# A change to a kernel

A Trainium2 kernel in raw Bass. Each change is traced through the code before it is run; then its result is given, and at the end why.

## The inputs

From the reference program:

~~~python
D_MODEL = 1024
BATCH = 1
SEQ = 256
DEPTH = 2
GRID_W = 64
HEAD_DIM = 64
A_Q_HEADS = 8
A_KV_HEADS = 2
A_GROUP = A_Q_HEADS // A_KV_HEADS
B_HEADS = 4
B_V_DIM = 2 * HEAD_DIM
A_WIDTH = A_Q_HEADS * HEAD_DIM
B_WIDTH = B_HEADS * B_V_DIM
A_Q_COLS = A_Q_HEADS * HEAD_DIM
A_KV_COLS = A_KV_HEADS * HEAD_DIM
B_QK_COLS = 2 * B_HEADS * HEAD_DIM
B_V_COLS = B_HEADS * B_V_DIM
IN_COLS = A_Q_COLS + 2 * A_KV_COLS + 2 * B_QK_COLS + B_V_COLS
N_BRANCH = 2
D_FF = 2816
Q_BLOCK = 128
ROPE_THETA = 10000.0
ROPE_AXIS_DIM = HEAD_DIM // 2
N_ADA = 9
EPS = 1e-6
CTX_LEN = 256
MIX_HALF = D_MODEL // 2
RET_HEADS = 4
RET_DV = MIX_HALF // RET_HEADS
RET_DK = RET_DV // 2
RET_DECAY_BASE = 5
GLA_HEADS = 4
GLA_DV = MIX_HALF // GLA_HEADS
GLA_DK = GLA_DV // 2
GLA_GATE_RANK = 16
GLA_GATE_TAU = 16.0
SCAN_CHUNK = 64
RET_QK = RET_HEADS * RET_DK
RET_V = RET_HEADS * RET_DV
GLA_QK = GLA_HEADS * GLA_DK
GLA_V = GLA_HEADS * GLA_DV
ATT_HEAD_DIM = 64
ATT_Q_HEADS = D_MODEL // ATT_HEAD_DIM
def setup_inputs(seed=0):
    out = dict(first_inputs(seed))
    for name, value in second_inputs(seed + 1).items():
        if name != "x":
            out[name + "_2"] = value
    return out
def setup_inputs(seed=0):
    import zlib
    import numpy as np
    out = dict(_drawn_inputs(seed))
    spreads = {}
    factors = {'ada_b': 4.479,
     'norm_g': 7.278,
     'qk_g': 8.0,
     'lam_p': 8.0,
     'subln_g': 8.0,
     'b_gate': 24.742,
     'final_g': 2.777,
     'ev_gla_gk_b_2': 8.0,
     'ev_gla_norm_g_2': 91.068,
     'od_sink_2': 34.157,
     'ev_ret_theta_2': 6.468}
    for name, (base, spread) in spreads.items():
        noise = np.random.default_rng([zlib.crc32(name.encode()), seed]).standard_normal(out[name].shape)
        drawn = base * np.exp(spread * noise) if base else spread * noise
        out[name] = __import__('jax').numpy.asarray(drawn.astype(out[name].dtype))
    for name, factor in factors.items():
        out[name] = (out[name] * factor).astype(out[name].dtype)
    return out
~~~

## The kernel

This version passes the check below. Parts that the changes do not touch are left out, as marked.

~~~python
from contextlib import ExitStack
import numpy as np
import concourse.bass as bass
from concourse import mybir
F32 = mybir.dt.float32
F32R = mybir.dt.float32r
ALU = mybir.AluOpType
ACT = mybir.ActivationFunctionType
AX_X = mybir.AxisListType.X
P = 128
T = 256
D = 1024
# ... lines 13 to 71 left out
        self.sem, self.name, self.book, self.count = sem, name, book, 0
# ... lines 73 to 80 left out
    def at(self, key):
        if self.book["known"]:
            return self.book[self.name, key]
        return 1
def program(nc, A, out_ap, book):
    ctx = ExitStack()
    with ctx:
# ... lines 88 to 112 left out
        R = ctx.enter_context(nc.psum_tensor("R", [P, 4, 512], F32))
        Y = ctx.enter_context(nc.psum_tensor("Y", [P, 4, 512], F32))
# ... lines 115 to 122 left out
        def part(at, blocks, width=T):
# ... lines 124 to 175 left out
        MODS = {
            "start": ([ada(0, 0), ada(0, 1)], []),
            "F0": ([ada(0, 2)], [ada(0, v) for v in range(3, 8)]),
# ... lines 179 to 199 left out
        PHASES = [("F0", 33), ("in0", 9), ("gate0", 8), ("out0", 8), ("F1", 33),
# ... lines 201 to 209 left out
        for name in ("F0", "F1", "F2", "F3", "Mc", "M0", "M1"):
            pair0[name] = n
            n += 11 if name[0] == "F" else 16
        ff0 = {name: i for i, name in enumerate(("F0", "F1", "F2", "F3", "Mc", "M0", "M1"))}
# ... lines 214 to 216 left out
        mod_step = sem("mod_step")
# ... lines 218 to 225 left out
        lrw_landed = signal("lrw_landed")
        out_landed = sem("out_landed")
        pe_out = signal("pe_out")
        act_out = signal("act_out")
        dve_out = signal("dve_out")
        x_split = signal("x_split")
        drained = signal("drained")
        drained_v = signal("drained_v")
        act_chain, dve_chain, pe_chain = sem("act_chain"), sem("dve_chain"), sem("pe_chain")
        START = 1
        hidp = hid[:].rearrange("p s f t -> p (s f) t")
        words = lambda ap: ap.rearrange("p b t -> p (b t)")
        rstd = hid[:, 2, 1, :]
        EVEN = {
            "proj": part(0, 24), "vtok": part(24, 8),
            "lrw": words(part(32, 1)).rearrange("p (k n) -> p k n", k=8),
            "gkw": arena[0:16, 33 * 256:35 * 256].rearrange("p (a n) -> p a n", a=2),
            "gkb": arena[0:1, 35 * 256:37 * 256].rearrange("p (a n) -> p a n", a=2),
            "eb": words(part(32, 1)), "ei": words(part(33, 1)),
            "kt": [part(34 + i, 2, P) for i in range(2)],
            "la": words(part(37, 4)).rearrange("p (d t f) -> p d t f", d=2, t=2),
            "fin": words(part(41, 4)).rearrange("p (u e) -> p u e", u=8),
            "ke": [words(part(45 + i, 1)) for i in range(2)],
            "sm": [words(hidp[:, 2 * i:2 * i + 2, :]) for i in range(2)],
            "sq": words(hidp[:, 4:6, :]), "lr": hidp[0:16, 4:6, :],
            "sp": [words(part(4 + 2 * i, 2)).rearrange("p (c e) -> p c e", c=4) for i in range(2)],
            "qd": [words(part(16 + i, 1)) for i in range(2)],
            "ki": [words(part(18 + i, 1)) for i in range(2)],
        }
        ODD = {
            "q": part(0, 8), "k": part(8, 2, 512), "v": part(12, 2, 512), "kdup": part(16, 4, 512),
            "vtok": part(24, 4), "p": [part(28 + 4 * i, 2, 512) for i in range(2)],
            "pt": [part(36 + 4 * i, 4) for i in range(2)],
        }
        one_block = lambda at: part(at, 1)[:, 0, :]
        beside_even = (part(24, 8), one_block(45), one_block(46), Y[:, 2, 0:T], Y[:, 3, 0:T])
        beside_mlp = (part(0, 8), one_block(8), one_block(9), R[:, 1, 0:T], R[:, 1, T:2 * T])
        STATS = {"n6": beside_even, "lc0": beside_even, "lx0": beside_mlp, "lc1": beside_mlp,
                 "n0": (part(24, 8), rstd, hid[:, 2, 0, :], None, R[:, 0, 0:T]),
                 "lx2": (nraw[:], one_block(8), one_block(9), R[:, 1, 0:T], R[:, 0, 0:T]),
                 "lx1": (part(24, 8), one_block(32), one_block(33), Y[:, 2, 0:T], Y[:, 3, 0:T])}
        alone = (nraw[:], rstd, hid[:, 2, 0, :], R[:, 1, 0:T], R[:, 0, 0:T])
        stats_of = lambda key: STATS.get(key, alone)
        EVEN_ORDER = (0, 1, 2, 3, 4, 5, 6, 7, 10, 11, 8, 9)
        MLP_LN = {"Mc": ("lx0", resx), "M0": ("lc1", resc)}
        EVEN_LN = {"c": ("n6", resx), "x": ("lc0", resc)}
        block = ctx.enter_context(nc.Block())
        @block.sync
        def _(sp):
            sp.wait_ge(dve_out.sem, dve_out.at("rows_clear0"))
            for g, o, k, c0, w, src in rows:
                sp.dma_start(arena[o:o + k, g * P + c0:g * P + c0 + w], src).then_inc(param_landed, 16)
            small = arena[0:1, 1024:1024 + 16 + 8 + 512]
            sp.dma_start(small[:, 0:16], A["od_sink_2"]).then_inc(param_landed, 16)
            sp.dma_start(small[:, 16:24], A["ev_ret_theta_2"].rearrange("a b c -> a (b c)")).then_inc(param_landed, 16)
            sp.dma_start(small[:, 24:536], A["lam_p"].rearrange("a b c -> (a b c)").rearrange("(a c) -> a c", a=1)).then_inc(param_landed, 16)
            def load(n, src, i=0, shape=(8, 256)):
                if n >= RING or not isinstance(i, int):
                    sp.wait_ge(lo_done, START + n - RING + 1 + 6 * i)
                dst = stage[:, n % RING, :].rearrange("p (a b) -> p a b", a=shape[0])
                sp.dma_start(dst, src).then_inc(chunk_landed[n % RING], 16)
            def cols(w, j, width=256):
                return w.rearrange("(k p) n -> p k n", p=P)[:, :, bass.ds(j * width, width)]
            def down_rows(w, j):
                return w.rearrange("(j f p) n -> j p f n", f=2, p=P)[bass.ds(j, 1), :, :, :] \
                        .rearrange("a p f n -> p (a f) n")
            def table_load(which, after):
                sp.wait_ge(*after)
                a = BASE_W + which * TABLE_W
                sp.dma_start(table[:], A["const"][:, a:a + TABLE_W]).then_inc(table_landed.sem, table_landed.dma(which))
            def ffn(name, l, i):
                n = first[name]
                g, u, d = A["ffn_wg"][l, i], A["ffn_wu"][l, i], A["ffn_wd"][l, i]
                load(n, cols(g, 0))
                load(n + 1, cols(u, 0))
                with sp.Fori(0, BODIES) as b:
                    for j in range(2):
                        load(n + 2 + 3 * j, cols(g, 2 * b + (1 + j)), b)
                        load(n + 3 + 3 * j, cols(u, 2 * b + (1 + j)), b)
                        load(n + 4 + 3 * j, down_rows(d, 2 * b + j), b, (2, 1024))
                load(n + 32, down_rows(d, 10), 0, (2, 1024))
            def mlp(name, l):
                n = first[name]
                w1, w2 = A["mlp_w1_2"][l], A["mlp_w2_2"][l]
                load(n, cols(w1, 0))
                with sp.Fori(0, BODIES) as b:
                    for j in range(3):
                        load(n + 1 + 2 * j, cols(w1, 3 * b + (1 + j)), b)
                        load(n + 2 + 2 * j, down_rows(w2, 3 * b + j), b, (2, 1024))
                load(n + 31, down_rows(w2, 15), 0, (2, 1024))
            def linear(name, w, k, at=0, first_chunk=0):
                for c in range(first_chunk, k):
                    load(first[name] + c, cols(w, at + c))
            def mixer(l):
                linear(f"in{l}", A["w_in"][l], 9)
                linear(f"gate{l}", A["w_gate"][l], 8)
                n = first[f"out{l}"]
                for c in range(2):
                    load(n + c, cols(A["w_ba"][l], c, 512), 0, (4, 512))
                for c in range(2):
                    load(n + 2 + c, cols(A["w_bb"][l], c, 512), 0, (4, 512))
                for c in range(4):
                    load(n + 4 + c, cols(A["w_o"][l], c))
            def even_small(which):
                sp.wait_ge(dve_out.sem, dve_out.at(("even_free", which)))
                e = EVEN
                key = lrw_landed
                sp.dma_start(e["lrw"], A["ev_w_in_2"][0].rearrange("(k p) n -> p k n", p=P)[:, :, 3072:3104]).then_inc(key.sem, key.dma((which, 0)))
                sp.dma_start(e["gkw"], A["ev_gla_gk_w_2"][0].rearrange("a r n -> r a n")).then_inc(key.sem, key.dma((which, 1)))
                sp.dma_start(e["gkb"], A["ev_gla_gk_b_2"].rearrange("a b n -> a (b n)")).then_inc(key.sem, key.dma((which, 2)))
            sp.wait_ge(mod_step, 6)
            ffn("F0", 0, 0)
            table_load(0, (param_landed, 16))
            mixer(0)
            ffn("F1", 0, 1)
            ffn("F2", 1, 0)
            mixer(1)
            ffn("F3", 1, 1)
            table_load(1, (dve_out.sem, dve_out.at("table_free")))
            ev = A["ev_w_in_2"][0]
            for c in range(12):
                if c == RING:
                    even_small("c")
                load(first["evc"] + c, cols(ev, EVEN_ORDER[c]))
            linear("evoc", A["ev_w_out_2"][0], 4)
            even_small("x")
            for c in range(12):
                load(first["evx"] + c, cols(ev, EVEN_ORDER[c]))
            linear("evox", A["ev_w_out_2"][0], 4)
            mlp("Mc", 0)
            mlp("M0", 0)
            linear("odc", A["od_w_qkv_2"][0], 2, 4)
            linear("odx", A["od_w_qkv_2"][0], 6)
            linear("odo", A["od_w_out_2"][0], 4)
            mlp("M1", 1)
            for a in range(2):
                sp.wait_ge(act_out.sem, act_out.at(("out", a)))
                sp.dma_start(out_ap[0, a * P:(a + 1) * P, :], words(part(4 * a, 4))).then_inc(out_landed, 16)
            sp.wait_ge(out_landed, 32)
        @block.gpsimd
        def _(pool):
            def mod_load(m, w, l, v, i=0):
                for q in range(4):
                    c = 4 * m + q
                    if c >= 2:
                        pool.wait_ge(mod_step, 2 * (c - 1) + 8 * i)
                    src = w[l].rearrange("(k p) n -> p k n", p=P)[:, 2 * q:2 * q + 2, bass.ds(v * 1024, 1024)]
                    pool.dma_start(modw[:, c % 2, :].rearrange("p (a b) -> p a b", a=2), src).then_inc(mod_landed[c % 2], 16)
# ... lines 374 to 382 left out
        def _(pe):
# ... lines 384 to 409 left out
            def keep_warm(bank, count):
                for _ in range(count):
                    mm(bank, zero.to_broadcast([P, P]), zero.to_broadcast([P, 512]), start=True, stop=True)
# ... lines 413 to 419 left out
            def down_chunk(n, slot, i, opens, ends=None):
                pe.wait_ge(lo_done, START + n + 1 + 6 * i)
                for d in range(8):
# ... lines 423 to 428 left out
                    if ends in MODS and d == 5:
                        turn_mod(ends, mod_first[ends] + len(MODS[ends][0]) + len(MODS[ends][1]) - 1)
                last.then_inc(chunk_used, 1)
            def ffn(name):
# ... lines 433 to 449 left out
                with pe.Fori(0, BODIES) as b:
                    for j in range(2):
                        up_gate(1 + j, n + 2 + 3 * j, b)
                        up(1 + j, n + 3 + 3 * j, b)
                        if j == 0:
                            turn_mod(name, m, b)
# ... lines 456 to 461 left out
            def mlp(name):
# ... lines 463 to 468 left out
                    up_chunk(n, R[:, 0, :], i)
                def down(j, n, i=0):
                    pe.wait_ge(hidden_ready, START + pr + j + 1 + 3 * i)
                    down_chunk(n, j % 3, i, False, name if j == 15 else None)
                up(0, n)
                if name in MLP_LN:
                    mean_sums(*MLP_LN[name])
                zero_y()
                if name in MLP_LN:
                    column_sums(MLP_LN[name][0])
                m = mod_first[name] + len(MODS[name][0]) - 1 if name in MODS else None
                with pe.Fori(0, BODIES) as b:
                    for j in range(3):
                        up(1 + j, n + 1 + 2 * j, b)
                        if j == 0 and m is not None:
                            turn_mod(name, m, b)
                        down(j, n + 2 + 2 * j, b)
                down(15, n + 31)
            def turn_mod(phase, m, i=0, banks=None):
                banks = R[:, 2:4, :] if banks is None else banks
                pe.wait_ge(mod_step, 8 * (m + 1) + 8 * i)
                if m > 0:
                    pe.wait_ge(mod_taken, m + i)
                for k in range(KB):
                    last = nc.tensor.transpose(banks[:, k // 4, (k % 4) * P:(k % 4 + 1) * P], macc_of(phase, m)[:, k * P:(k + 1) * P], ident)
                last.then_inc(mod_turned, 1)
            def column_sums(key):
                src, _, _, _, out = stats_of(key)
                if key == "n6":
                    pe.wait_ge(dve_out.sem, dve_out.at((key, "res", 3)))
                if key in ("lx0", "lc1"):
                    pe.wait_ge(dve_out.sem, dve_out.at((key, "centered", 3)))
                for h in range(4):
                    pe.wait_ge(act_out.sem, act_out.at((key, "sq", h)))
                    for k in range(2 * h, 2 * h + 2):
                        last = mm(out, ones, src[:, k, :], start=k == 0, stop=k == 7, skip_group_check=True)
                last.then_inc(pe_out.sem, pe_out.next((key, "sum")))
            def mean_sums(key, src):
                if key in ("lc0", "lx1"):
                    pe.wait_ge(dve_out.sem, dve_out.at((key, "res", 3)))
                for k in range(8):
                    if k % 2 == 0:
                        pe.wait_ge(dve_out.sem, dve_out.at((key, "res", k // 2)))
                    last = mm(stats_of(key)[3], ones, src[:, k, :], start=k == 0, stop=k == 7, skip_group_check=True)
                last.then_inc(pe_out.sem, pe_out.next((key, "mean")))
            def rms_stat(key):
                column_sums(key)
                if key != "n0":
                    keep_warm(R[:, 1, :], 22)
            def ln_stat(key, res):
                mean_sums(key, res)
                column_sums(key)
                if key != "lx3":
                    keep_warm(R[:, 2, :], 36)
            def transpose(out, src, n=P):
                return nc.tensor.transpose(out, src, ident[0:n, 0:n])
            nparam = 16 * (len(rows) + 4)
            pe.wait_ge(param_landed, nparam)
            pe.wait_ge(dve_out.sem, dve_out.at("rows_clear0"))
            for g in range(groups):
                last = transpose(R[:, 0, g * P:(g + 1) * P], arena[:, g * P:(g + 1) * P])
            last.then_inc(pe_out.sem, pe_out.next("params"))
            for s, (src, res) in enumerate(((arena[:, 2048:4096], resx), (nraw[:].rearrange("p b t -> p (b t)"), resc))):
                v = src.rearrange("p (a d) -> p a d", a=2)
                pe.wait_ge(x_landed, 16 * (s + 1))
                for k in range(KB):
                    for a in range(2):
                        last = transpose(Y[:, k // 2, (k % 2) * T + a * P:(k % 2) * T + (a + 1) * P],
                                         v[:, a, k * P:(k + 1) * P])
                last.then_inc(pe_out.sem, pe_out.next(("turned", s)))
                if s == 0:
# ... lines 540 to 551 stand in the diff
                proj = part(0, 18)
                first_chunk(n, R[:, 0, :], ("in", l))
                qk_banks = ((0, 2, Y[:, 0, :]), (2, 2, Y[:, 1, :]), (4, 1, R[:, 3, 0:T]))
                for c in range(9):
                    if c >= 3:
                        pe.wait_ge(drained.sem, drained.at(("in", l, c - 3)))
                    if c:
                        up_chunk(n + c, R[:, c % 3, :])
                    if c == 3:
                        for g, (a, w, bank) in enumerate(qk_banks):
                            pe.wait_ge(act_out.sem, act_out.at(("hsq", l, g)))
                            mm(bank, K("blk"), words(part(18, 5)[:, a:a + w, :]), start=True, stop=True) \
                                .then_inc(pe_out.sem, pe_out.next(("hsum", l, g)))
                    if c == 4:
                        turn_mod(f"in{l}", mod_first[f"in{l}"], banks=Y[:, 2:4, :])
                    if c == 5:
                        for g, (a, w, bank) in enumerate(qk_banks):
                            pe.wait_ge(dve_out.sem, dve_out.at(("normed", l, g)))
                            mm(bank, K("rot"), words(proj[:, a:a + w, :]), start=True, stop=True) \
                                .then_inc(pe_out.sem, pe_out.next(("rot", l, g)))
                    if c == 7:
                        pe.wait_ge(dve_out.sem, dve_out.at(("roped", l, 2)))
                        for e, sel in enumerate(("sel_even", "sel_odd")):
                            last = mm(R[:, 3, e * T:(e + 1) * T], K(sel), proj[:, 4, :], start=True, stop=True)
                        last.then_inc(pe_out.sem, pe_out.next(("kdup", l)))
                pe.wait_ge(drained.sem, drained.at(("in", l, 8)))
                pe.wait_ge(act_out.sem, act_out.at(("kdup", l)))
                for t in range(2):
                    transpose(R[:, 3, t * P:(t + 1) * P], proj[:, 5, t * P:(t + 1) * P])
                last = None
                for t in range(2):
                    for h in range(4):
                        last = transpose(R[:, t, h * P:(h + 1) * P], proj[:, 14 + h, t * P:(t + 1) * P])
                last.then_inc(pe_out.sem, pe_out.next(("vtok", l)))
                kdup = part(34, 2)
                vtok_a = part(36, 2, P)
                vtok_d = part(37, 2, 512)
                turned = nraw[:].rearrange("p b t -> p (b t)")
                pt_a = turned[:, 0:1024].rearrange("p (h k q) -> p h k q", h=2, k=2)
                pt_d = turned[:, 1024:1536].rearrange("p (k q) -> p k q", k=2)
                prob = lambda s: (part(41, 2), hid[:, 0, :, :]) if s % 2 == 0 else (hid[:, 1, :, :], hid[:, 2, :, :])
                def scores(s):
                    hp, qt = s // 2, s % 2
                    if s >= 2:
                        pe.wait_ge(act_out.sem, act_out.at(("exp", l, s - 2)))
                    for h in range(2):
                        q = proj[64 * h:64 * h + 64, hp, qt * P:(qt + 1) * P]
                        kv = (2 * hp + h) // 4
                        last = mm(R[:, 2 + s % 2, h * T:(h + 1) * T], q, kdup[64 * h:64 * h + 64, kv, :], start=True, stop=True)
                        if h == 0:
                            fence(last)
                    last.then_inc(pe_out.sem, pe_out.next(("sa", l, s)))
                    for m in range(2):
                        f = m * 4 + hp
                        r = 64 * (f % 2)
                        last = mm(Y[:, s % 2, m * T:(m + 1) * T], proj[r:r + 64, 6 + f // 2, qt * P:(qt + 1) * P],
                                  proj[r:r + 64, 10 + f // 2, :], start=True, stop=True)
                    last.then_inc(pe_out.sem, pe_out.next(("sd", l, s)))
                def turn(s):
                    pa, pd = prob(s)
                    pe.wait_ge(dve_out.sem, dve_out.at(("prob", l, s)))
                    if s >= 1:
                        pe.wait_ge(drained.sem, drained.at(("pt", l, s - 1)))
                    for h in range(2):
                        for k in range(2):
                            last = transpose(Y[:, 2, (2 * h + k) * P:(2 * h + k + 1) * P], pa[:, h, k * P:(k + 1) * P])
                    for k in range(2):
                        last = transpose(Y[:, 3, k * P:(k + 1) * P], pd[:, 0, k * P:(k + 1) * P])
                    last.then_inc(pe_out.sem, pe_out.next(("pt", l, s)))
                def values(hp):
                    pe.wait_ge(drained.sem, drained.at(("pt", l, 2 * hp + 1)))
                    if hp >= 1:
# ... lines 624 to 635 left out
                for s in range(8):
                    scores(s)
                    if s == 0:
                        pe.wait_ge(act_out.sem, act_out.at(("vtok", l)))
# ... lines 640 to 644 left out
                    if s == 0:
                        turn_mod(f"in{l}", mod_first[f"in{l}"] + 1, banks=Y[:, 2:4, :])
# ... lines 647 to 653 left out
                for c in range(4):
# ... lines 655 to 669 left out
                    if c == 0:
                        pe.wait_ge(act_out.sem, act_out.at(("osq", l)))
# ... lines 672 to 678 left out
            def even(which):
                e = EVEN
                proj, vtok = e["proj"], e["vtok"]
                E = EVEN
# ... lines 683 to 689 left out
                for c in range(12):
# ... lines 691 to 705 left out
                    if which == "x" and c in (5, 10):
                        turn_mod("evx", mod_first["evx"] + c // 10, banks=Y[:, 2:4, :])
                    if c == 2:
                        pe.wait_ge(act_out.sem, act_out.at(("lr", which)))
# ... lines 710 to 719 left out
                pe.wait_ge(act_out.sem, act_out.at(("la", which)))
# ... lines 721 to 727 left out
                keep_warm(R[:, 0, :], 6)
                def head_out(u):
                    return Y[:, 2 + (u // 2) % 2, :]
                def decays(u):
                    kind, blk, d = u // 4, (u // 2) % 2, u % 2
                    if kind == 1:
                        pe.wait_ge(dve_out.sem, dve_out.at(("la", which)))
                        if u >= 5:
                            pe.wait_ge(act_out.sem, act_out.at(("ee", which, u - 1)))
# ... lines 737 to 759 left out
                def states(u):
                    kind, blk, b = u // 4, (u // 2) % 2, u % 2
                    pe.wait_ge(drained.sem, drained.at(("ke", which, u)))
                    if u == 0:
                        pe.wait_ge(act_out.sem, act_out.at(("vt", which)))
# ... lines 765 to 777 left out
                def outputs(u):
# ... lines 779 to 789 left out
                    for h in range(2):
                        if h == 1:
                            fence(last)
                        for c in range(4):
                            last = mm(o[:, h * T + 64 * c:h * T + 64 * (c + 1)],
                                      E["sp"][b][64 * h:64 * h + 64, c, :],
# ... lines 796 to 798 left out
                def norm_sums(p):
                    pe.wait_ge(act_out.sem, act_out.at(("osq", which, p)))
                    mm(Y[:, p % 2, :], ones, E["sq"], start=True, stop=True) \
                        .then_inc(pe_out.sem, pe_out.next(("osum", which, p)))
                for u in range(8):
# ... lines 804 to 806 left out
                    if u < 3:
                        keep_warm(R[:, 0, :], 3)
# ... lines 809 to 811 left out
                    if u < 3:
                        keep_warm(R[:, 0, :], 3)
# ... lines 814 to 816 left out
                keep_warm(R[:, 0, :], 6)
                n = first["evo" + which]
                pe.wait_ge(act_out.sem, act_out.at(("orstd", which, 2)))
                first_chunk(n, Y[:, 0, :], ("evo", which), lambda: (norm_sums(3), keep_warm(R[:, 0, :], 16)))
                for c in range(1, 4):
                    up_chunk(n + c, Y[:, c, :])
            def odd():
# ... lines 824 to 829 left out
                keep_warm(R[:, 3, :], 36)
# ... lines 831 to 854 left out
                pe.wait_ge(act_out.sem, act_out.at("odvt"))
# ... lines 856 to 858 left out
                pe.wait_ge(act_out.sem, act_out.at("odkdup"))
                def scores(h):
                    r = 64 * (h % 2)
                    if h >= 2:
                        pe.wait_ge(act_out.sem, act_out.at(("odexp", h - 2)))
# ... lines 864 to 900 left out
            ffn("F0")
# ... lines 902 to 919 left out
            for k in range(KB):
                if k % 2 == 0:
                    pe.wait_ge(act_out.sem, act_out.at(("final", "n", k // 2)))
# ... lines 923 to 926 left out
        def _(act):
# ... lines 928 to 933 left out
            def done(ins, key):
                ins.then_inc(act_out.sem, act_out.next(key))
            def conv(n, i=0):
                if isinstance(i, int) and n + 6 * i >= NCH:
                    return
                s = n % RING
                act.wait_ge(chunk_landed[s], 16 * (n // RING + 1) + 32 * i)
                if n >= RING:
                    act.wait_ge(chunk_used, n - RING + 1 + 6 * i)
                nc.scalar.copy(whi[:, s, :], stage[:, s, :]).then_inc(hi_done, 1)
# ... lines 944 to 994 left out
            def squares(key, src, ready):
                nc.scalar.preload_act_table_set(LN_EXP)
                for h in range(4):
                    if key == "n0":
                        act.wait_ge(act_out.sem, act_out.at(("turned", 0)))
# ... lines 1000 to 1037 left out
            for s, res in enumerate((resx, resc)):
                act.wait_ge(pe_out.sem, pe_out.at(("turned", s)))
                done(nc.scalar.copy(res[:].rearrange("p b t -> p (b t)").rearrange("p (b t) -> p b t", b=4), Y[:]), ("turned", s))
# ... lines 1041 to 1051 left out
            def mixer(l):
# ... lines 1053 to 1077 left out
                turned = nraw[:].rearrange("p b t -> p (b t)")
                pt_a = turned[:, 0:1024].rearrange("p (h k q) -> p (h k) q", h=2, k=2)
                pt_d = turned[:, 1024:1536].rearrange("p (k q) -> p k q", k=2)
# ... lines 1081 to 1141 left out
            def even(which):
                E = EVEN
# ... lines 1144 to 1275 left out
            rms("n0", "F0", 0, 0)
            ffn("F0")
# ... lines 1278 to 1312 left out
        def _(dve):
# ... lines 1314 to 1323 left out
            def conv(n, i=0):
                if isinstance(i, int) and n + 6 * i >= NCH:
                    return
                s = n % RING
                dve.wait_ge(hi_done, n + 1 + 6 * i)
                v.tensor_tensor(wlo[:, s, :], stage[:, s, :], whi[:, s, :].bitcast(F32), ALU.subtract).then_inc(lo_done, 1)
            def mod_step_op(phase, m, which, t, i=0):
# ... lines 1331 to 1336 left out
                if t == 0:
                    if m > 1:
                        dve.wait_ge(mod_turned, m + i)
                    v.tensor_scalar(acc, w, cc, None, ALU.mult).then_inc(mod_step, 1)
                else:
                    dve.wait_ge(mod_step, 8 * m + t + 8 * i)
                    v.scalar_tensor_tensor(out=acc, in0=w, scalar=cc, in1=acc, op0=ALU.mult, op1=ALU.add).then_inc(mod_step, 1)
            def mod_single(phase, q, lo, hi):
                for t in range(lo, hi):
                    mod_step_op(phase, mod_first[phase] + q, MODS[phase][0][q][3], t)
# ... lines 1347 to 1350 left out
            def take_mod(m, i=0, banks=None):
                banks = R[:, 2:4, :] if banks is None else banks
                dve.wait_ge(mod_turned, m + 1 + i)
                dst = mcol[:, 8 * m:8 * m + 8] if isinstance(i, int) else mcol[:, bass.ds(8 * i + 8 * m, 8)]
                v.tensor_reduce(dst, banks.rearrange("p a (k n) -> p (a k) n", k=4), AX_X, ALU.add).then_inc(mod_taken, 1)
# ... lines 1356 to 1378 left out
            def ffn(name):
# ... lines 1380 to 1382 left out
                mod_single(name, 0, 0, 4)
# ... lines 1384 to 1386 left out
                mod_single(name, 0, 4, 8)
                with dve.Fori(0, BODIES) as b:
                    for j in range(2):
# ... lines 1390 to 1395 left out
                        if j == 0:
                            take_mod(m, b)
# ... lines 1398 to 1405 left out
            def mlp(name):
# ... lines 1407 to 1412 left out
                if name in MODS:
                    mod_single(name, 0, 6, 8)
# ... lines 1415 to 1419 left out
                def body(b):
                    for j in range(3):
# ... lines 1422 to 1424 left out
                        if name in MODS and j == 0:
                            take_mod(mod_first[name], b)
# ... lines 1427 to 1446 left out
            def ff_residual(name, key, res, gain, chunks):
                for b in range(4):
# ... lines 1449 to 1453 left out
                    if b == 1 and name in MODS:
                        take_mod(mod_first[name] + BODIES)
                        mod_bias(name, BODIES)
            def out_residual(key, n, res, gain, next_split=None, mods=None):
                for b in range(4):
# ... lines 1459 to 1462 left out
                    elif mods is not None:
                        mod_single(mods, 0, 2 * b, 2 * b + 2)
# ... lines 1465 to 1473 left out
            def split_lo(key, src=None, at=0, blocks=KB, q=0):
                src = nraw if src is None else src
                for h in range(blocks // 2):
                    dve.wait_ge(act_out.sem, act_out.at((key, "xhi", q + h)))
# ... lines 1478 to 1485 left out
            def take_root(key, eps):
                dve.wait_ge(act_out.sem, act_out.at((key, "rstd")))
# ... lines 1488 to 1497 left out
                link(v.scalar_tensor_tensor(out=ec("scale"), in0=mc(("ada", l, 3 * i + 1), 0, 8), scalar=1.0,
                                            in1=pc("norm_g", 24 * l + 8 * i, 8), op0=ALU.add, op1=ALU.mult))
                take_root(key, 1e-6)
                normal_split(key, target, resx, lambda k: mc(("ada", l, 3 * i), k))
            def normal_split(key, target, res, shift):
                rs = stats_of(key)[1]
                def normal(q):
                    for k in (2 * q, 2 * q + 1):
                        last = v.scalar_tensor_tensor(out=nraw[:, k, :], in0=res[:, k, :], scalar=ec("scale", k, 1), in1=rs,
                                                      op0=ALU.mult, op1=ALU.mult)
                    done(last, (target, "n", q))
                def lo(q):
                    dve.wait_ge(act_out.sem, act_out.at((target, "xhi", q)))
                    for k in (2 * q, 2 * q + 1):
                        last = v.scalar_tensor_tensor(out=xlo[:, k, :], in0=nraw[:, k, :], scalar=shift(k),
                                                      in1=xhi[:, k, :].bitcast(F32), op0=ALU.add, op1=ALU.subtract)
                    last.then_inc(x_split.sem, x_split.next((target, q)))
                normal(0)
                for q in range(1, 4):
                    normal(q)
                    lo(q - 1)
                lo(3)
            def ln(key, res, layer, i):
                ln_center(key, res)
                ln_finish(key, res, layer, i)
            def ln_center(key, res):
                dve.wait_ge(pe_out.sem, pe_out.at((key, "mean")))
                own((key, "res", 3))
                for h in range(4):
                    x = res[:, 2 * h:2 * h + 2, :]
                    done(v.scalar_tensor_tensor(out=x, in0=wide(stats_of(key)[3], 2), scalar=-1.0 / D, in1=x,
                                                op0=ALU.mult, op1=ALU.add), (key, "centered", h))
            def ln_finish(key, res, layer, i):
                take_root(key, 1e-5)
                link(v.tensor_tensor(res[:], res[:], wide(stats_of(key)[1]), ALU.mult))
                g, b = 16 * layer + 8 * i, 16 * layer + 8 * i
                for k in range(KB):
                    last = v.tensor_scalar(res[:, k, :], res[:, k, :], pc("ln_g", g + k), pc("ln_b", b + k), ALU.mult, ALU.add)
                link(last)
            def ln_modulated(key, res, layer, i, target, which, mod_layer, vec):
                at = 16 * layer + 8 * i
                link(v.scalar_tensor_tensor(out=ec("scale"), in0=mc(("mod", mod_layer, vec + 1, which), 0, 8), scalar=1.0,
                                            in1=pc("ln_g", at, 8), op0=ALU.add, op1=ALU.mult))
                link(v.scalar_tensor_tensor(out=ec("shift"), in0=mc(("mod", mod_layer, vec + 1, which), 0, 8), scalar=1.0,
                                            in1=pc("ln_b", at, 8), op0=ALU.add, op1=ALU.mult))
                done(v.tensor_tensor(ec("shift"), ec("shift"), mc(("mod", mod_layer, vec, which), 0, 8), ALU.add), (target, "shift"))
                take_root(key, 1e-5)
                own((target, "shift"))
                normal_split(key, target, res, lambda k: ec("shift", k, 1))
            def normal_residual(key, res, layer, i):
                at = 16 * layer + 8 * i
                link(v.tensor_tensor(res[:], res[:], wide(stats_of(key)[1]), ALU.mult))
                for k in range(KB):
                    last = v.tensor_scalar(res[:, k, :], res[:, k, :], pc("ln_g", at + k), pc("ln_b", at + k), ALU.mult, ALU.add)
                link(last)
            def modulated(key, res, which, layer, vec, split=True):
                link(v.tensor_scalar(ec("scale"), mc(("mod", layer, vec + 1, which), 0, 8), 1.0, None, ALU.add))
                affine(key, res, lambda k: ec("scale", k, 1), lambda k: mc(("mod", layer, vec, which), k))
                if split:
                    split_lo(key)
                else:
                    own((key, "n", 3))
            for i, count in enumerate((lo_done, gated_done, hidden_ready, act_done)):
                v.memset(stat[:, 72 + i:73 + i], 0.0).then_inc(count, START)
            done(v.memset(arena[:, (groups - 1) * P:groups * P], 0.0), "rows_clear0")
            dve.wait_ge(act_out.sem, act_out.at("cact"))
            mod_single("start", 0, 0, 8)
            dve.wait_ge(pe_out.sem, pe_out.at("params"))
            done(v.tensor_copy(pcol[:], R[:, 0, :]), "pcol")
            small = arena[0:1, 1024:1024 + 536]
            lam = small[:, 24:536].rearrange("p (x a n) -> p x a n", x=4, a=2)
# ... lines 1569 to 1574 stand in the diff
            dve.wait_ge(act_out.sem, act_out.at("lamexp"))
            e = stat[0:1, 0:4].rearrange("p (l a) -> p l a", a=2)
            link(v.tensor_tensor(stat[0:1, 4:6], e[:, :, 1], e[:, :, 0], ALU.subtract))
            for l in range(2):
                lam_init = 0.8 - 0.6 * float(np.exp(-0.3 * l))
# ... lines 1580 to 1585 stand in the diff
            lg = ec("lg_all").rearrange("p (a h) -> p a h", h=2)
            v.tensor_copy(ec("lg")[0:64, :], lg[0:64, :, 0])
# ... lines 1588 to 1597 stand in the diff
                ff_residual(name, key, resx, lambda k: ec("g2x", k, 1), 33)
            def mixer(l):
                n = first[f"in{l}"]
                proj = part(0, 18)
                dve.wait_ge(table_landed.sem, table_landed.at(0))
                cos, sin = cos_sin[:, 0, :], cos_sin[:, 1, :]
                m = mod_first[f"in{l}"]
                qk_banks = ((0, 2, Y[:, 0, :]), (2, 2, Y[:, 1, :]), (4, 1, R[:, 3, 0:T]))
                def rotate(g):
                    a, w, bank = qk_banks[g]
                    own(("normed", l, g))
                    rope(("roped", l, g), ("rot", l, g), proj[:, a:a + w, :], bank, part(28 + a, w), w, cos, sin)
                steps = (2, 2, 2, 2, 1, 2, 1, 1, 3)
                t = 0
                for c in range(9):
                    conv(n + c + 2)
                    if c == 4:
                        take_mod(m, banks=Y[:, 2:4, :])
                        for g, (a, w, _) in enumerate(qk_banks):
                            dve.wait_ge(act_out.sem, act_out.at(("hrstd", l, g)))
                            gain = pcol[:, row_at["qk_g", l, a // 4]:row_at["qk_g", l, a // 4] + 1]
                            done(v.scalar_tensor_tensor(out=words(proj[:, a:a + w, :]), in0=words(proj[:, a:a + w, :]), scalar=gain,
                                                        in1=words(part(23 + a, w)), op0=ALU.mult, op1=ALU.mult), ("normed", l, g))
                    if c == 6:
                        rotate(2)
                        rotate(0)
                    if c == 7:
                        rotate(1)
                    for _ in range(steps[c]):
                        mod_single(f"in{l}", t // 8, t % 8, t % 8 + 1)
                        t += 1
                prob = lambda s: (part(41, 2), hid[:, 0, :, :]) if s % 2 == 0 else (hid[:, 1, :, :], hid[:, 2, :, :])
                dist = qk_table
                def maxima(s):
                    pa, pd = prob(s)
                    o = 20 * (s % 2)
                    h, qt = s // 2, s % 2
                    slope = 2.0 ** (-8.0 * (h + 1) / 4)
                    dve.wait_ge(pe_out.sem, pe_out.at(("sa", l, s)))
                    v.tensor_reduce(stat[:, o:o + 2], R[:, 2 + s % 2, :].rearrange("p (h k) -> p h k", h=2), AX_X, ALU.max)
                    dve.wait_ge(pe_out.sem, pe_out.at(("sd", l, s)))
                    if s >= 2:
                        dve.wait_ge(pe_out.sem, pe_out.at(("pt", l, s - 2)))
                    link(v.scalar_tensor_tensor(out=pd, in0=dist[:, qt, :].unsqueeze(1).to_broadcast([P, 2, T]), scalar=-slope / SCALE,
                                                in1=Y[:, s % 2, :].rearrange("p (m k) -> p m k", m=2), op0=ALU.mult, op1=ALU.add))
                    link(v.tensor_reduce(stat[:, o + 2:o + 4], pd, AX_X, ALU.max))
                    done(v.tensor_scalar(stat[:, o + 4:o + 8], stat[:, o:o + 4], -SCALE, None, ALU.mult), ("max", l, s))
                def normalise(s):
                    pa, pd = prob(s)
                    o = 20 * (s % 2)
                    dve.wait_ge(act_out.sem, act_out.at(("exp", l, s)))
                    link(v.reciprocal(stat[:, o + 12:o + 16], stat[:, o + 8:o + 12]))
                    link(v.tensor_scalar(stat[:, o + 15:o + 16], stat[:, o + 15:o + 16], ec("neglam", l, 1), None, ALU.mult))
                    v.tensor_scalar(pd[:, 0, :], pd[:, 0, :], stat[:, o + 14:o + 15], None, ALU.mult).then_inc(dve_chain, 1)
                    links[0] += 1
                    for h in range(2):
                        v.tensor_scalar(pa[:, h, :], pa[:, h, :], stat[:, o + 12 + h:o + 13 + h], None, ALU.mult)
                    dve.wait_ge(dve_chain, links[0])
                    done(v.scalar_tensor_tensor(out=pd[:, 0, :], in0=pd[:, 1, :], scalar=stat[:, o + 15:o + 16], in1=pd[:, 0, :],
                                                op0=ALU.mult, op1=ALU.add), ("prob", l, s))
                n = first[f"gate{l}"]
                for s in range(8):
                    maxima(s)
                    conv(n + s + 2)
                    normalise(s)
                    if s == 0:
                        take_mod(m + 1, banks=Y[:, 2:4, :])
                        mod_bias(f"in{l}")
                split_lo(("branch_a", l), src=proj[:, 0:4, :], blocks=4)
                n = first[f"out{l}"]
                gates = part(18, 16)
                tmp = part(0, 4)
                for c in range(4):
                    conv(n + c + 2)
                    if c == 1:
                        dve.wait_ge(act_out.sem, act_out.at(("orstd", l)))
# ... lines 1674 to 1706 left out
            def even(which, res):
                E = EVEN
# ... lines 1709 to 1712 left out
                for c in range(12):
# ... lines 1714 to 1720 left out
                    if which == "x":
                        if c < 10:
                            lo, hi = (0, 2, 4, 6, 7, 8)[c % 5], (0, 2, 4, 6, 7, 8)[c % 5 + 1]
                            mod_single("evx", c // 5, lo, hi)
                        if c in (5, 10):
                            take_mod(mod_first["evx"] + c // 10, banks=Y[:, 2:4, :])
                        if c == 10:
                            mod_bias("evx")
                    if c == 4:
                        dve.wait_ge(act_out.sem, act_out.at(("la", which)))
# ... lines 1731 to 1736 left out
                def decays(u):
                    kind, blk, d, b = u // 4, (u // 2) % 2, u % 2, u % 2
                    q, k = proj[:, 12 * kind + blk, :], proj[:, 12 * kind + 2 + blk, :]
                    dve.wait_ge(act_out.sem, act_out.at(("ee", which, u)))
# ... lines 1741 to 1756 left out
                def scan(u):
                    d, b = u % 2, u % 2
                    sp = E["sp"][b]
# ... lines 1760 to 1762 left out
                    if which == "c":
                        link(v.memset(sp[:, order[0], :], 0.0))
                    else:
                        link(v.tensor_copy(sp[:, order[0], :], E["fin"][:, u, :]))
                    for i, c in enumerate(order):
# ... lines 1768 to 1770 left out
                        dst = sp[:, order[i + 1], :] if i < 3 else E["fin"][:, u, :]
                        last = v.scalar_tensor_tensor(out=dst, in0=sp[:, c, :], scalar=col, in1=R[:, 3, c * P:(c + 1) * P],
# ... lines 1773 to 1775 left out
                def y_out(p):
                    kind, blk = p // 2, p % 2
                    dve.wait_ge(act_out.sem, act_out.at(("orstd", which, p)))
# ... lines 1779 to 1810 left out
            def odd():
# ... lines 1812 to 1842 left out
                def normalise(h):
                    o = 20 * (h % 2)
                    dve.wait_ge(act_out.sem, act_out.at(("odexp", h)))
# ... lines 1846 to 1858 left out
            rms("n0", "F0", 0, 0)
            conv(1)
            ffn("F0")
            ada_residual("F0", "n1", 0, 0)
# ... lines 1863 to 1924 left out
~~~

## The check

Each version is built for the chip and then run in the instruction-level simulator with its race detector on. The run must end, and the outputs must be finite and agree with the reference within bounds. A version can fail by a data race, a semaphore race, a deadlock, NaN or inf, wrong values, a read of memory that it has not written, or a refusal by the build. The simulator fills memory that was never written with NaN and refuses most reads of bytes that still belong to an earlier tile.

## Change 1, to the kernel above

~~~diff
--- before.py
+++ after.py
@@ -540,12 +540,12 @@
                     pe.wait_ge(act_out.sem, act_out.at(("turned", 0)))
                     pe.wait_ge(dve_out.sem, dve_out.at("pcol"))
                     rms_stat("n0")
+                    turn_mod("start", 0)
             small = arena[0:1, 1024:1024 + 536]
             mm(R[:, 1, 0:24], ones[0:1, :], small[:, 0:24], start=True, stop=True).then_inc(pe_out.sem, pe_out.next("small"))
+            turn_mod("start", 1)
             pe.wait_ge(dve_out.sem, dve_out.at("lam"))
             mm(R[:, 1, 0:2], ones[0:1, :], stat[0:1, 4:6], start=True, stop=True).then_inc(pe_out.sem, pe_out.next("lam"))
-            turn_mod("start", 0)
-            turn_mod("start", 1)
             keep_warm(R[:, 1, :], 24)
             def mixer(l):
                 n = first[f"in{l}"]
@@ -1569,6 +1569,8 @@
             prod = arena[0:1, 1600:1600 + 256].rearrange("p (x n) -> p x n", x=4)
             link(v.tensor_tensor(prod, lam[:, :, 0, :], lam[:, :, 1, :], ALU.mult))
             done(v.tensor_reduce(stat[0:1, 0:4], prod, AX_X, ALU.add), "lamdot")
+            mod_single("start", 1, 0, 8)
+            take_mod(0)
             dve.wait_ge(pe_out.sem, pe_out.at("small"))
             v.tensor_copy(ec("sink"), R[:, 1, 0:16])
             done(v.tensor_copy(ec("theta"), R[:, 1, 16:24]), "small")
@@ -1580,6 +1582,8 @@
                 last = v.tensor_scalar(stat[0:1, 4 + l:5 + l], stat[0:1, 4 + l:5 + l], -lam_init, None, ALU.add)
                 v.tensor_scalar(ec("sub", l, 1), pc("subln_g", l), 1.0 - lam_init, None, ALU.mult)
             done(last, "lam")
+            conv(0)
+            take_mod(1)
             dve.wait_ge(pe_out.sem, pe_out.at("lam"))
             v.tensor_copy(ec("neglam"), R[:, 1, 0:2])
             dve.wait_ge(act_out.sem, act_out.at("lg"))
@@ -1588,10 +1592,6 @@
             link(v.tensor_copy(ec("lg")[64:128, :], lg[64:128, :, 1]))
             v.tensor_scalar(pc("b_gate", 0, 32), pc("b_gate", 0, 32), 0.5, None, ALU.mult)
             done(v.tensor_scalar(ec("neglg"), ec("lg"), -1.0, None, ALU.mult), "neglg")
-            mod_single("start", 1, 0, 8)
-            take_mod(0)
-            conv(0)
-            take_mod(1)
             mod_bias("start")
             def ada_residual(name, key, l, i):
                 link(v.tensor_scalar(ec("g2x"), mc(("ada", l, 3 * i + 2), 0, 8), 0.5, None, ALU.mult))
~~~

### Trace

1. The diff by hunk.
- Hunk 1 (PE): `turn_mod("start", 0)` moves into `if s == 0`, after `rms_stat("n0")`; `turn_mod("start", 1)` moves between the "small" and "lam" matmuls. Touches `R[:, 2:4, :]`, `mod_step`, `mod_taken`, `mod_turned`.
- Hunk 2 (DVE): `mod_single("start", 1, 0, 8)` and `take_mod(0)` now follow "lamdot". Touches the accumulator of m=1, `modw`, `mcol[:, 0:8]`.
- Hunk 3 (DVE): `conv(0)` and `take_mod(1)` now follow "lam". Touches `wlo[:, 0]`, `hi_done`, `lo_done`, `mcol[:, 8:16]`.
- Hunk 4 (DVE): the old four calls go; `mod_bias("start")` stays.

2. Counts. `turn_mod` m=0 waits `mod_step` ≥ 8 and raises `mod_turned` to 1. m=1 waits `mod_step` ≥ 16 and `mod_taken` ≥ 1, then gives 2. `take_mod(0)` waits `mod_turned` ≥ 1; `take_mod(1)` waits ≥ 2. Each counter has one incrementing engine, and its increments keep their sequence. No `pe_out` or `dve_out` signal is moved, so the keyed values are unchanged.

3. Does `turn_mod("start", 0)` block early? It needs 8 steps from `mod_single("start", 0, 0, 8)`, which DVE runs after "cact" and ahead of `done(... "pcol")`. PE has already waited for "pcol". The 8 steps precede "pcol" on DVE, so the wait is met.

4. Does `mod_single("start", 1, 0, 8)` need anything later? At t=0 `if m > 1` is false; t=1..7 wait `mod_step` ≥ 9..15, its own increments. Pool chunks c=4..7 wait `mod_step` ≥ 6, 8, 10, 12, all DVE counts. `take_mod(0)` needs `rms_stat("n0")` finished; the squares wait `("turned", 0)` on ACT, before ACT's `rms("n0", ...)` call completes. The ACT placement of these squares relative to "lamexp" and "lg" is in left-out lines.

5. Is there a cycle through PE's second turn? New PE order: "small" matmul, wait `mod_step` ≥ 16 and `mod_taken` ≥ 1, 8 transposes, wait "lam". New DVE order: steps 9–16, `take_mod(0)`, wait PE "small", wait "lamexp", "lam", `conv(0)`, `take_mod(1)`, wait PE "lam". Both PE conditions are produced before DVE waits for "small". PE reaches `mod_turned` = 2 without needing "lam". The PE–DVE chain unwinds.

6. A cycle through ACT? In the passing order PE blocked in `rms_stat("n0")` ahead of the "small" matmul, so the n0 squares cannot lie behind anything that needs "small", such as "lg" from `ec("theta")`. "lamdot" is still signalled before the moved calls, so "lamexp" is not held. PE's `("turned", 1)` now comes after `mod_step` ≥ 8, met in step 3.

7. `conv(0)` waits `hi_done` ≥ 1. ACT's `conv(0)` waits `chunk_landed[0]` ≥ 16; SP loads chunk 0 after `mod_step` ≥ 6, with n < RING and no `lo_done` wait. Does ACT's `conv(0)` stand behind a signal DVE now gives later? Only "neglg" is printed between the new and old positions; "lam" and "small" are already given. If ACT waited for PE "lam", PE gives it after DVE "lam", also earlier than `conv(0)`. The ACT lines 1041–1051 are left out, so a wait on "neglg" there is not visible. ACT waiting "small" then producing "lg" before `conv(0)` needs nothing later from DVE.

8. PSUM `R[:, 2:4]`. First turn writes banks 2, 3; printed earlier uses are `R[:, 0]` (params, n0 sum) and `Y`. `take_mod(0)` reads after `mod_turned` ≥ 1, attached to the last transpose; the Trainium skill page "TensorE: Matmul & The Clock Gate" states matmuls complete in program order. The second turn overwrites only after `mod_taken` ≥ 1. `take_mod(1)` reads after 2. Transposes use banks 2, 3 while DVE copies from bank 1: separate banks.

9. Bank `R[:, 1]`. The "lam" matmul overwrites columns 0:2 after DVE "lam", issued after both "small" copies, as before. `keep_warm(R[:, 1, :], 24)` writes all 512 columns, and DVE reads `R[:, 1, 0:2]` into `ec("neglam")`.
Old order: `keep_warm` followed `turn_mod("start", 1)`, which waited `mod_taken` ≥ 1, and `take_mod(0)` stood on DVE after `v.tensor_copy(ec("neglam"), R[:, 1, 0:2])`. That wait ordered the copy before the overwrite.

10. New order: `keep_warm` directly follows the "lam" matmul. PE's last wait is `dve_out.at("lam")`, signalled before the neglam copy. `keep_warm` as printed holds no wait: 24 × `mm(bank, zero..., start=True, stop=True)`. The neglam copy is ordered after the "lam" matmul only; nothing orders it against the 24 zero matmuls on bank 1. The Trainium skill page "PSUM — Partial Sum Buffer" states a TensorE write with a VectorE read on one bank × quadrant collides. With `conv(0)` and `take_mod(1)` ahead of it, the copy likely reads zeros as well.

11. `mod_bias("start")` still follows both takes; `mcol[:, 0:16]` is written earlier than before, and the reader's lines are left out.

12. Weighing. The waits of steps 3–7 close on the printed lines. The unordered pair on `R[:, 1, 0:2]` (`keep_warm` write, neglam read) exists on every schedule, since the `mod_taken` wait that covered it now sits ahead of the read. The race detector should report it at start-up, before a zeroed `neglam` could show as wrong values. The forecast is a data race.

Verdict before the run: it fails with a data race (chance of passing: 5 in 100).

### Result

The version failed with a data race.

~~~text
PsumBankConflict: PSUM bank conflict (core 0): DVE READ(R) and the earlier PE WRITE(R) both use PSUM bank 1, partitions 0-31, and nothing orders them: the earlier instruction is PE instruction #81 and engine DVE is only synchronized with PE instructions through #62.
Prior Instruction I-1180 :  PE Matmult out=[dt.float32@R_set+512:[[2048, 128], [1, 512]]] in=[dt.bfloat16@base_set+3334:[[3344, 128], [0, 512]], dt.bfloat16@base_set+3334:[[3344, 128], [0, 128]]] start_tensor_calc=True stop_tensor_calc=True tile_size=(128, 128) tile_position=(0, 0) 
Current Instruction I-13318 : DVE TensorCopy wait:S[pe_out]>=6 out=[dt.float32@ecol_set+16:[[160, 128], [1, 2]]] in=[dt.float32@R_set+512:[[2048, 128], [1, 2]]] 
~~~

## Trying a fix

Step 10 found it: the 512-column write at `R_set+512` (PE #81) is a matmul of `keep_warm(R[:, 1, :], 24)`, and the two-column `TensorCopy` I-13318 is the `neglam` copy. Its `S[pe_out]>=6` counts params, turned 0, n0 sum, turned 1, small and lam, covering PE only through #62.

~~~diff
--- before.py
+++ after.py
@@ -547,4 +547,5 @@
             pe.wait_ge(dve_out.sem, dve_out.at("lam"))
             mm(R[:, 1, 0:2], ones[0:1, :], stat[0:1, 4:6], start=True, stop=True).then_inc(pe_out.sem, pe_out.next("lam"))
+            pe.wait_ge(dve_out.sem, dve_out.at("neglg"))
             keep_warm(R[:, 1, :], 24)
             def mixer(l):
~~~

DVE signals "neglg" after the `neglam` copy, so all 24 zero matmuls now follow that read. The old `mod_taken` wait also stood behind "neglg", and no count changes. The new risk is a deadlock: "neglg" now needs `conv(0)`, whose ACT half is left out. PE has already given "lam" and both turns, and its first chunk needs `conv(0)` anyway, so a cycle is unlikely. A second hidden race remains possible. Chance of passing: 88 in 100.

The patched version passed the check.

The pass confirms that no race or deadlock remained in the simulator; the patched version was not run on a chip. The patch cures the fault and keeps every moved call. It orders a little more than needed: "neglg" also waits for ACT's "lg" and comes after the DVE instructions that follow the copy. Waiting for `conv(0)` and `take_mod(1)` is not part of that excess, since the `neglam` copy itself stands behind both on DVE. That PE's first chunk "needs `conv(0)` anyway" was a guess at left-out lines.

## Why change 1 failed

The deciding rule comes from the message and from the Trainium skill page "PSUM — Partial Sum Buffer": two engines on one bank and quadrant need a semaphore between them. In the passing kernel both waits of `turn_mod("start", 1)`, `mod_step` ≥ 16 and `mod_taken` ≥ 1, supplied it. A chip could be harmed (not run): an overlap raises `PSUM_COLLISION`, and a late copy reads the warm-up result.

The trace in hindsight. Steps 9 and 10 decided it, and they hold. Step 9 left out the second cover in the passing kernel, `mod_step` ≥ 16 in the same `turn_mod`. Steps 4, 7 and 11 rested on left-out ACT and reader lines and said so; step 6 inferred ACT's order from the passing PE order. The patched version keeps the moved DVE calls and both turns in place, which settles the deadlock doubts of steps 4 to 7 in the simulator. No second fault showed.

To carry over. When a call that contains semaphore waits is moved on one engine, check the instructions that used to follow it, warm-up matmuls included, for PSUM banks whose accesses by another engine, reads or writes, were ordered only by those waits.
